# A change to a kernel

A Trainium2 kernel in raw Bass. Each change is traced through the code before it is run; then its result is given, and at the end why.

## The inputs

From the reference program:

~~~python
D_MODEL = 1024
BATCH = 1
SEQ = 256
DEPTH = 2
N_A = DEPTH // 2
N_B = DEPTH - N_A
N_META = 16
POOL_WINDOWS = (2, 4, 8, 16)
N_POOL_GROUPS = len(POOL_WINDOWS)
POOL_GROUP_DIM = D_MODEL // N_POOL_GROUPS
MAX_WINDOW = max(POOL_WINDOWS)
N_HEADS = 8
QK_NOPE_DIM = 128
QK_ROPE_DIM = 64
V_HEAD_DIM = 128
Q_LORA_RANK = 384
KV_LORA_RANK = 256
ROPE_THETA = 10000.0
ATTN_SCALE = (QK_NOPE_DIM + QK_ROPE_DIM) ** -0.5
Q_BLOCK = 128
N_EXPERT_GROUPS = 4
EXPERTS_PER_GROUP = 8
N_EXPERTS = N_EXPERT_GROUPS * EXPERTS_PER_GROUP
TOP_K_IN_GROUP = 2
D_EXPERT = 256
MOE_GROUP_ROWS = 256
RMS_EPS = 1e-6
NEG_INF = -1e30
D_FF = 2816
NORM_EPS = 1e-6
NSA_HEADS = 8
NSA_KV_HEADS = 2
NSA_GROUP = NSA_HEADS // NSA_KV_HEADS
NSA_HEAD_DIM = 64
CMP_BLOCK = 32
CMP_STRIDE = 16
SEL_BLOCK = 64
SEL_TOPK = 16
WINDOW = 512
FORCE_SCORE = 1e4
SSD_HEADS = 16
SSD_HEAD_DIM = 64
SSD_D_INNER = SSD_HEADS * SSD_HEAD_DIM
SSD_GROUPS = 2
SSD_STATE = 128
SSD_CONV = 4
SSD_CHUNK = 128
SSD_NORM_EPS = 1e-5
def setup_inputs(seed=0):
    out = dict(first_inputs(seed))
    for name, value in second_inputs(seed + 1).items():
        if name != "x":
            out[name + "_2"] = value
    return out
def setup_inputs(seed=0):
    import zlib
    import numpy as np
    out = dict(_drawn_inputs(seed))
    spreads = {}
    factors = {'b_q_norm': 3.362,
     'router_g_bias': 3.202,
     'a_cmp_pe_k_2': 191.128,
     'a_cmp_pe_v_2': 8.0,
     'c_w1_2': 8.0,
     'c_w2_2': 8.0,
     'c_ln_b_2': 5.739,
     'c_k_k_2': 7.438}
    for name, (base, spread) in spreads.items():
        noise = np.random.default_rng([zlib.crc32(name.encode()), seed]).standard_normal(out[name].shape)
        drawn = base * np.exp(spread * noise) if base else spread * noise
        out[name] = __import__('jax').numpy.asarray(drawn.astype(out[name].dtype))
    for name, factor in factors.items():
        out[name] = (out[name] * factor).astype(out[name].dtype)
    return out
~~~

## The kernel

This version passes the check below. Parts that the changes do not touch are left out, as marked.

~~~python
import math
from contextlib import ExitStack
import numpy as np
import concourse.bass as bass
from concourse import mybir
F32 = mybir.dt.float32
F32R = mybir.dt.float32r
ALU = mybir.AluOpType
ACT = mybir.ActivationFunctionType
AX = mybir.AxisListType.X
P = 128
D = 1024
KT = D // P
SEQ = 256
N_META = 16
L1 = SEQ + N_META
Q_TILES_1 = [(0, 128), (128, 128), (256, 16)]
# ... lines 18 to 23 stand in the diff
ROPE = 64
V_DIM = 128
Q_LORA = 384
# ... lines 27 to 33 left out
CAP = 32
# ... lines 35 to 39 left out
CMP_BLOCK = 32
CMP_STRIDE = 16
N_CMP = (SEQ - CMP_BLOCK) // CMP_STRIDE + 1
# ... lines 43 to 51 left out
RC = 32
N_RC = SEQ // RC
QW = D // 4
RW_HEAD_AT = [8 * (f // 4) + 4 * par + f % 4 for f in range(KT) for par in range(2)]
# ... lines 56 to 74 stand in the diff
    c[:, C_ID:C_ID + P] = np.eye(P)
    c[:, C_ONE:C_ONE + P] = 1.0
    c[:, C_CAUSAL:C_CAUSAL + P] = np.where(p[None, :] <= p[:, None], 0.0, NEG)
    c[:, C_TRI:C_TRI + P] = p[:, None] <= p[None, :]
    for m in range(P):
        if m % 64 < 32:
# ... lines 81 to 87 stand in the diff
    c[:, C_SIN:C_SIN + L1] = np.sin(ang)
    for i in range(2):
        for n in range(N_CMP):
            c[:, C_CMPM + i * (N_CMP + 1) + n] = (n * CMP_STRIDE + CMP_BLOCK - 1) <= (p + i * P)
    tc = np.arange(RC)
    c[:, C_RWK:C_RWK + RC] = (p[:, None] % RC) < tc[None, :]
    c[:, C_RWK + RC:C_RWK + 2 * RC] = (p[:, None] % RC) <= tc[None, :]
    c[:, C_IOTA:C_IOTA + 8] = 8.0 - np.arange(8)
    c[:, C_HSEL:C_HSEL + 2] = (p[:, None] // 64) == np.arange(2)[None, :]
    c[:, C_TWO:C_QUART] = p[:, None] % 64 == np.arange(N_GROUPS + N_EXP)[None, :]
    c[:, C_QUART] = p % 32 == 0
    c[:, C_SLOT:C_SLOT + CAP] = 1 + np.arange(CAP)
    c[:, C_SINH:C_SINH + L1] = np.where(p[:, None] % 64 < 32, -1.0, 1.0) * c[:, C_SIN:C_SIN + L1]
    c[:, C_QUAD:C_QUAD + 4] = p[:, None] // CAP == np.arange(4)[None, :]
    c[:, C_TAIL:C_TAIL + N_META] = np.where(np.arange(N_META)[None, :] <= p[:, None] % 32 - 16, 0.0, NEG)
    return c
# ... lines 104 to 219 left out
    feed_forward("ffn2_1")
    return plan
# ... lines 222 to 228 stand in the diff
    a["rows"], a["rows_rest"] = rows[0:SEQ].reshape(-1), rows[SEQ:].reshape(-1)
    for name, w in matrix_sources(i).items():
# ... lines 231 to 239 left out
    rows = np.concatenate([np.asarray(i[n]).reshape(-1) for n in ("b_dt_bias_2", "b_a_log_2", "b_d_skip_2", "b_norm_w_2")])
    a["ssd_rows"] = np.broadcast_to(rows[None], (P, len(rows))).reshape(-1)
    rows = np.stack([np.asarray(i[n]).reshape(-1)[RW_QUADS].reshape(4, QW) for n in ("c_ln_g_2", "c_ln_b_2")], axis=1)
    a["ln_rows"] = np.repeat(rows, RC, axis=0).reshape(-1)
# ... lines 244 to 254 left out
class Signal:
    def __init__(self, nc, name):
        self.sem = nc.alloc_semaphore(name)
        self.given = self.base = 0
# ... lines 259 to 261 left out
    def at(self, n):
        return self.sem, self.base + n
    def one(self):
        self.given += 1
        return self.sem, 1
    def dma(self):
        self.given += 16
        return self.sem, 16
    def now(self):
        return self.sem, self.given
class Stream:
    def __init__(self, nc, ins):
# ... lines 274 to 276 left out
        self.units, at = [], {}
# ... lines 278 to 280 left out
        for name in at:
            size = 0
            for _, i, rows, n in sorted(u for u in self.units if u[0] == name):
                at[name].append(ins[name][size:size + rows * n].rearrange("(p n) -> p n", p=rows))
                size += rows * n
        self.sources = [at[name][i] for name, i, _, _ in self.units]
        self.assign()
# ... lines 288 to 293 stand in the diff
        for u, (name, _, _, _) in enumerate(self.units):
            if name.startswith("router"):
# ... lines 296 to 312 left out
    def buf(self, u):
        _, _, rows, n = self.units[u]
        if self.slot[u] < SLOTS:
            return self.W[0:rows, self.slot[u], 0:n]
# ... lines 317 to 322 stand in the diff
    def advance_one(self, sp):
        u = self.issued
# ... lines 325 to 329 left out
            return False
        if self.before[u] is not None:
# ... lines 332 to 337 stand in the diff
    def advance(self, sp):
        while self.advance_one(sp):
            pass
class Core:
    def __init__(self, nc, ins):
        self.nc, self.ins = nc, ins
        self.signals, self.spare, self.stage, self.posts = {}, [], 0, 0
# ... lines 345 to 347 left out
        with nc.sbuf_tensor("rs", [P, 2, L1], F32) as self.rs:
            pass
        self.spread = nc.alloc_sbuf_tensor("spread", [P, 2, L1], F32R)
        self.cst = nc.alloc_sbuf_tensor("cst", [P, C_END], F32)
        self.vec = nc.alloc_sbuf_tensor("vec", [P, VEC_ROWS], F32)
        self.stream = Stream(nc, ins)
        self.ps = nc.alloc_psum_tensor("ps", [P, 8, 512], F32)
# ... lines 355 to 359 left out
    def sig(self, name):
        if name not in self.signals:
            self.signals[name] = self.spare.pop() if self.spare else Signal(self.nc, name)
        return self.signals[name].begin()
# ... lines 364 to 369 stand in the diff
    def fullest(self, engine, count):
        return engine.value_load(count[0:1, 0:1], min_val=0, max_val=L1)
    def con(self, at, n=P):
        return self.cst[:, at:at + n]
    def col(self, name, i=0, n=1):
        at = VEC_AT[name] + i
        return self.vec[:, at:at + n]
def link(eng, signal, instruction):
    instruction.then_inc(*signal.one())
    eng.wait_ge(*signal.now())
# ... lines 380 to 382 left out
        self.name, self.x, self.store, self.T, self.token_tiles, self.by, self.after, self.onto = name, x, store, T, tiles, by, after, onto
# ... lines 384 to 390 left out
class Linears:
    def __init__(self, K, group):
        self.K, self.group = K, group
        self.loads = [(g, b) for g in group for b in range(len(g.loads))]
    def run(self, before, banks=8):
        K, nc, S = self.K, self.K.nc, self.K.stream
        made = K.sig("lin_made")
        stored = {"vector": K.sig("lin_stored_v"), "scalar": K.sig("lin_stored_s")}
        units = [S.take(g.name, b) for g, b in self.loads]
# ... lines 400 to 403 left out
        given = {"vector": 0, "scalar": 0}
# ... lines 405 to 462 left out
def pool_mixer(K):
    nc, I, S = K.nc, K.ins, K.stream
    gt = KT // POOL_G
    band_unit, w_unit = S.take("pool_band"), S.take("pool_w")
    with ExitStack() as ctx:
        def sb(name, shape):
            return ctx.enter_context(nc.sbuf_tensor(name, shape, F32))
        rest, st = sb("pool_rest", [N_META, D]), sb("pool_st", [P, 3, 3])
        scaled_band = sb("pool_scaled_band", [P, POOL_G * (2 * REACH + N_META)])
        flat = lambda b: b[:].rearrange("p k t -> p (k t)")
# ... lines 473 to 478 stand in the diff
        wg = S.buf(w_unit).rearrange("p (a n) -> p a n", n=gt * P)
        head, tail, vec_in, given = K.sig("rows_head"), K.sig("rows_tail"), K.sig("vec_given"), K.sig("rows_given")
        eps_set, squared_a, squared_v, rooted, inverse = (K.sig(n) for n in ("eps_set", "squared", "squared_v", "rooted", "inverse"))
        scaled, mixed, stored_a, stored_v, made = (K.sig(n) for n in ("scaled", "mixed", "tile_stored_a", "tile_stored", "tile_made"))
        S.free(band_unit, scaled.at(3))
# ... lines 484 to 486 left out
        def _(sp):
            sp.dma_start(rows[:, 0], I["rows"][0:P * D].rearrange("(p n) -> p n", p=P)).then_inc(*head.dma())
            sp.dma_start(rest[:], I["rows_rest"].rearrange("(p n) -> p n", p=N_META)).then_inc(*tail.dma())
            sp.dma_start(rows[:, 1], I["rows"][P * D:].rearrange("(p n) -> p n", p=P)).then_inc(*tail.dma())
            sp.dma_start(K.vec[:], I["vectors"].rearrange("(p n) -> p n", p=P)).then_inc(*vec_in.dma())
# ... lines 492 to 498 stand in the diff
        def _(pe):
            def mix(g):
                for m in range(gt):
# ... lines 502 to 508 left out
                    nc.tensor.matmul(out(SEQ, L1), rest[:, col], scaled_band[0:N_META, 2 * whole + g * N_META:2 * whole + (g + 1) * N_META],
                                     start=False, stop=True).then_inc(*mixed.one())
            def project(g):
                pe.wait_ge(*stored_a.at(g + 1))
                pe.wait_ge(*stored_v.at(g + 1))
                for m in range(gt):
                    for k in range(gt):
# ... lines 516 to 521 stand in the diff
            pe.wait_ge(*S.arrived(w_unit))
            project(0)
            for g in range(2, POOL_G):
# ... lines 525 to 528 left out
        def _(act):
            eps = K.eps[:, EPS.index(1e-6):EPS.index(1e-6) + 1]
            act.wait_ge(*eps_set.at(2))
            link(act, K.act_step, nc.scalar.activation(st[:, 2, 0:1], eps, ACT.Sqrt))
            act.wait_ge(*tail.at(32))
            for part, (n, x) in enumerate(((N_META, rest[:]), (P, rows[:, 1]))):
                link(act, K.act_step, nc.scalar.activation(junk[0:n, 1], x, ACT.Square, accum_out=st[0:n, 0, 2 - part:3 - part]))
            act.wait_ge(*squared_v.at(1))
            nc.scalar.activation(st[:, 1], st[:, 0], ACT.Sqrt, bias=eps, scale=1.0 / D).then_inc(*rooted.one())
            act.wait_ge(*inverse.at(1))
            act.wait_ge(*S.arrived(band_unit))
            n, at, width = parts[1]
            nc.scalar.activation(scaled_band[0:n, at:at + width], band[0:n, at:at + width], ACT.Copy, scale=st[0:n, 2, 1:2]).then_inc(*scaled.one())
# ... lines 542 to 544 left out
            for g in range(POOL_G):
                f = g * gt
                act.wait_ge(*mixed.at(f + 1))
# ... lines 548 to 553 stand in the diff
            nc.vector.memset(st[:, 0], 1.0).then_inc(*eps_set.one())
            dve.wait_ge(*eps_set.at(2))
            dve.wait_ge(*head.at(16))
            link(dve, K.dve_step, nc.vector.tensor_tensor(junk[:, 0], rows[:, 0], rows[:, 0], ALU.mult))
            nc.vector.reduce_sum(st[:, 0, 0:1], junk[:, 0], AX).then_inc(*squared_v.one())
# ... lines 559 to 562 left out
            for i in (0, 2):
                n, at, width = parts[i]
                nc.vector.tensor_scalar(scaled_band[0:n, at:at + width], band[0:n, at:at + width], st[0:n, 2, i:i + 1], None, ALU.mult).then_inc(*scaled.one())
            dve.wait_ge(*vec_in.at(16))
            nc.vector.tensor_tensor(K.first_gain[:], K.col("final_norm", 0, KT), K.col("norm_gains_2", 0, KT), ALU.mult)
            def store(g):
                f = g * gt + 1
                dve.wait_ge(*mixed.at(f + 1))
# ... lines 571 to 576 left out
            for g in range(POOL_G):
                store(g)
                if g == 1:
                    dve.wait_ge(*given.now())
                if g >= 2:
# ... lines 582 to 588 stand in the diff
    link(dve, K.dve_step, nc.vector.tensor_tensor(score, mask, iota, ALU.mult))
    link(dve, K.dve_step, nc.vector.reduce_max(top, score, AX))
    link(dve, K.dve_step, nc.vector.tensor_tensor(mask, score, top.to_broadcast([P, 3, n]), ALU.is_equal))
REST = 32 + N_META
def moe(K, layer, gain):
    nc, S = K.nc, K.stream
    with ExitStack() as ctx:
        def sb(name, shape, dt=F32):
            return ctx.enter_context(nc.sbuf_tensor(f"{name}_{layer}", shape, dt))
        gate, pos = sb("gate", [P, 3, N_EXP]), sb("pos", [P, 3, N_EXP])
        count = sb("count", [1, 1], mybir.dt.int32)
        with nc.sbuf_tensor(f"x_all_{layer}", [P, KT + 1, L1], F32) as x_all:
            pass
        xhl, xr = sb("x_hl", [P, 2, 2, D], F32R), sb("xr", [REST, D], F32R)
# ... lines 603 to 607 left out
        counted, placed, priced = K.sig("counted"), K.sig("pos_ready"), K.sig("gates_ready")
# ... lines 609 to 660 left out
def route(K, layer, room, gain, small, gate, pos, count, x, counted, placed, priced, x_taken, xl_made):
    nc, S_ = K.nc, K.stream
    nr = N_GROUPS + N_EXP
    xh, xl, xr = x
# ... lines 665 to 669 left out
    logits, biased = K.sig("logits"), K.sig("biased")
    scaled, squared, summed, rooted = K.sig("scaled"), K.sig("squared"), K.sig("summed"), K.sig("rooted")
# ... lines 672 to 674 left out
    rest_cleared = K.sig("rest_cleared")
# ... lines 676 to 678 left out
    def tensor(pe):
        pe.wait_ge(*S_.arrived(unit))
        for k in range(KT):
            pe.wait_ge(*scaled.at(k + 1))
            g = 64 * (k % 2)
            mm = nc.tensor.matmul(K.ps[g:g + 64, 6, 0:L1], wr[:, k], K.xn[:, k], start=k < 2, stop=k >= KT - 2, tile_position=(0, g))
        mm.then_inc(*logits.one())
        for k in range(KT):
            pe.wait_ge(*squared.at(k + 1))
            g = 32 * (k % 4)
            mm = nc.tensor.matmul(K.ps[g:g + 32, 7, 0:L1], K.con(C_ONE, 32), K.sq[:, k], start=k < 4, stop=k >= KT - 4, tile_position=(0, g))
        mm.then_inc(*summed.one())
        def turn(n):
            half, i = divmod(n, 3)
            t0, tn = Q_TILES_1[i]
            for k in range(4):
                mm = nc.tensor.transpose(K.ps[0:tn, n, k * P:(k + 1) * P], K.xn[:, 4 * half + k, t0:t0 + tn], K.con(C_ID))
# ... lines 696 to 698 left out
        for i, (t0, tn) in enumerate(Q_TILES_1):
            mm = nc.tensor.matmul(K.ps[0:tn, 7, AT + i:AT + i + 1], sums[:, t0:t0 + tn], K.con(C_QUART, 1), start=True, stop=True)
        mm.then_inc(*by_tokens.one())
        pe.wait_ge(*logits_out.at(1))
        for i, (t0, tn) in enumerate(Q_TILES_1):
            mm = nc.tensor.matmul(K.ps[0:tn, 6, AT + i * nr:AT + (i + 1) * nr], lgT[:, t0:t0 + tn], K.con(C_TWO, nr), start=True, stop=True)
# ... lines 705 to 710 stand in the diff
        for i in range(3):
            for j in range(i + 1):
                kn_ = Q_TILES_1[j][1]
# ... lines 714 to 719 stand in the diff
            tn = Q_TILES_1[i][1]
            to = (xh[:, i] if i < 2 else xr[0:N_META])[:, half * 512:(half + 1) * 512]
# ... lines 722 to 728 left out
        eps = EPS.index(1e-6)
        nc.scalar.activation(small[:, 0:2, 20:21].rearrange("p i a -> p (i a)"), K.ps[:, 7, AT:AT + 2], ACT.Sqrt, bias=K.eps[:, eps:eps + 1], scale=1.0 / D)
        nc.scalar.activation(small[0:N_META, 2, 20:21], K.ps[0:N_META, 7, AT + 2:AT + 3], ACT.Sqrt, bias=K.eps[0:N_META, eps:eps + 1],
                             scale=1.0 / D).then_inc(*rooted.one())
        act.wait_ge(*inverse.at(1))
        act.wait_ge(*rest_cleared.at(1))
# ... lines 735 to 744 left out
    def vector(dve, choose_first, copy_first, copy_second, copy_last):
        def do(ins):
            link(dve, K.dve_step, ins)
        v = nc.vector
        S = lambda a, b: small[:, :, a:b]
        groups = lambda ap: ap.rearrange("p t (g e) -> p t g e", g=N_GROUPS)
        of_group = S(12, 16).rearrange("p t (g e) -> p t g e", e=1).to_broadcast([P, 3, N_GROUPS, PER_GROUP])
# ... lines 752 to 758 stand in the diff
        v.tensor_copy(lgT, K.ps[:, 6, 0:L1]).then_inc(*logits_out.one())
        dve.wait_ge(*rooted.at(1))
# ... lines 761 to 767 left out
        last.then_inc(*biased.one())
        dve.wait_ge(*biased.now())
        G = lg[:, :, 0:N_GROUPS]
        do(v.reduce_max(S(8, 9), G, AX))
        v.tensor_tensor(S(0, 4), G, S(8, 9).to_broadcast([P, 3, 4]), ALU.subtract).then_inc(*ex.one())
        do(v.tensor_tensor(S(12, 16), G, S(8, 9).to_broadcast([P, 3, 4]), ALU.is_equal))
# ... lines 774 to 799 left out
        v.tensor_tensor(pos[:], K.ps[:, 7, 0:3 * N_EXP].rearrange("p (t e) -> p t e", t=3), mask, ALU.mult).then_inc(*placed.one())
        dve.wait_ge(*placed.at(1))
# ... lines 802 to 820 left out
def experts_in_slots(K, layer, ctx, xs, gate, pos, x, placed, x_taken, xl_made, xn_free, gu, dn, gu_done, dn_done):
    nc, S = K.nc, K.stream
    ET = D_EXP // P
    xh, xl, xr = x
    def sb(name, shape, dt=F32):
        return ctx.enter_context(nc.sbuf_tensor(f"{name}_{layer}", shape, dt))
# ... lines 827 to 839 left out
    def tensor(pe, first=False):
        def gather(i, half, parts=(0, 1, 2)):
# ... lines 842 to 852 left out
            for t in parts:
# ... lines 854 to 856 left out
                else:
                    nc.tensor.matmul(to, selr[:, i % 2], xr[:, f], start=False, stop=True).then_inc(x_made.sem, 1)
# ... lines 859 to 972 left out
    def scalar(act):
# ... lines 974 to 984 left out
        nc.scalar.copy(of_quad[:, 0:1], K.con(C_QUAD, 1)).then_inc(xn_free.sem, 1)
        act.wait_ge(*xn_free.at(1))
        for k in range(KT):
# ... lines 988 to 992 left out
            nc.scalar.copy(of_quad[:, k % 4:k % 4 + 1], K.con(C_QUAD, 1)).then_inc(gu_done.sem, 1)
# ... lines 994 to 1010 left out
    def vector(dve, first=""):
# ... lines 1012 to 1024 left out
        def price(i):
            dve.wait_ge(spread_taken.sem, i + 1)
            v.tensor_tensor(of_quad[:], of_quad[:], K.con(C_QUAD, 4), ALU.mult).then_inc(gate_ready.sem, 1)
# ... lines 1028 to 1167 left out
def store_tokens(K, post, out):
    nc = K.nc
    saved = K.sig("out_saved")
    with nc.Block() as block:
        @block.sync
        def _(sp):
            for k in range(0, KT, 2):
                sp.wait_ge(*post.updated.at(k + 2))
                sp.dma_start(out[:, k:k + 2], K.h[:, k:k + 2, 0:SEQ]).then_inc(*saved.dma())
# ... lines 1177 to 1184 left out
def mla(K, slots):
    nc = K.nc
    with ExitStack() as ctx:
# ... lines 1188 to 1190 left out
        def sb(label, shape):
            return ctx.enter_context(nc.sbuf_tensor(label, shape, F32R))
# ... lines 1193 to 1199 left out
def project_heads(K, oT, units, first_parts):
# ... lines 1201 to 1203 left out
    with ExitStack() as ctx:
        def sb(label, shape):
            return ctx.enter_context(nc.sbuf_tensor(label, shape, F32R))
# ... lines 1207 to 1259 left out
def mla_heads(K, oT, passing, first_parts):
    nc, S = K.nc, K.stream
    units = [("head", h) for h in range(4)] + [("tail", 0)] + [("head", h) for h in range(4, 8)] + [("tail", 1)]
# ... lines 1263 to 1267 left out
    with ExitStack() as ctx:
        def sb(name, shape):
            return ctx.enter_context(nc.sbuf_tensor(name, shape, F32))
# ... lines 1271 to 1280 left out
        rs = K.rs[:, 1]
        dkv, dq = [S.take("dkv", j) for j in range(2)], [S.take("dq", j) for j in range(2)]
# ... lines 1283 to 1316 left out
        def _(pe):
# ... lines 1318 to 1325 left out
            def fill(f):
# ... lines 1327 to 1329 left out
                bank, h = 6 + f % 2, 2 * p + i
# ... lines 1331 to 1340 left out
                else:
                    pe.wait_ge(*S.arrived(uq[p]))
                    at = {"qn": i * P, "qa": 2 * P, "qb": 3 * P}[what]
                    for k in range(3):
                        mm = nc.tensor.matmul(K.ps[:, bank, 0:L1], S.buf(uq[p])[:, k * 512 + at:k * 512 + at + P], cqn[:, k], start=k == 0, stop=k == 2)
# ... lines 1346 to 1348 left out
            down(dkv, 0, hk, 0).then_inc(*c_made.one())
            down(dkv, 1, hk, 1).then_inc(*c_made.one())
            pe.wait_ge(*sq_added.at(3))
            nc.tensor.matmul(K.ps[:, 7, 0:L1], K.con(C_ONE), K.sq[:, 0], start=True, stop=True).then_inc(*summed.one())
            down(dkv, 2, hk, 2).then_inc(*c_made.one())
            pe.wait_ge(*hq_made.at(1))
            down(dq, 0, hq, 3).then_inc(*q_made.one())
            pe.wait_ge(*csq_made.at(1))
# ... lines 1357 to 1362 stand in the diff
            pe.wait_ge(*kr_made.at(1))
            fill(0)
            fill(1)
            pe.wait_ge(*qsq_made.at(1))
            nc.tensor.matmul(K.ps[:, 0, 0:L1], K.con(C_ONE), lsq[:, 0], start=True, stop=True).then_inc(*q_summed.one())
# ... lines 1368 to 1451 left out
        def _(act):
            def root(summed, bank, scale, to, made):
                act.wait_ge(*summed.at(1))
                nc.scalar.activation(to, K.ps[:, bank, 0:L1], ACT.Sqrt, bias=K.eps[:, 0:1], scale=scale).then_inc(*made.one())
            def store(f):
# ... lines 1457 to 1460 left out
                bank, h = 6 + f % 2, 2 * p + i
# ... lines 1462 to 1476 left out
            for u in range(n + 1):
# ... lines 1478 to 1488 left out
                if u >= 1:
# ... lines 1490 to 1495 left out
                    else:
                        nc.scalar.copy(PT[:, w % 2, 0:2 * P], K.ps[:, 2 + w % 2, 0:2 * P])
                        last = nc.scalar.copy(PT[0:N_META, w % 2, 2 * P:W], K.ps[0:N_META, 2 + w % 2, 2 * P:W])
# ... lines 1499 to 1508 left out
            nc.scalar.copy(l3h[:], S.buf(wo[3])[:, 0:FIRST * 256]).then_inc(*w_high.one())
        @block.vector
# ... lines 1511 to 1516 stand in the diff
                dve.wait_ge(*root_made.at(1))
                do(vv.reciprocal(latr[:, 1], latr[:, 0]))
                for k in range(dst.shape[1]):
                    last = vv.scalar_tensor_tensor(out=dst[:, k], in0=src[:, k], scalar=K.col(gain, k), in1=latr[:, 1], op0=ALU.mult, op1=ALU.mult)
                return last
            def rotated(p):
                f = tiles.index((p, "qa", 0))
# ... lines 1524 to 1615 left out
class PostNorm:
    def __init__(self, K, gain, factor, rows_at=4):
        self.K, self.gain, self.grow, self.rows_at = K, gain, factor ** -2, rows_at
        K.posts += 1
        sig = lambda name: K.sig(f"post_{name}_{K.posts % 2}")
# ... lines 1621 to 1623 left out
        self.y = K.sq[:].rearrange("p k t -> p (k t)")[:, 0:2 * D].rearrange("p (t n) -> p t n", t=2)
        self.junk = K.xn[:].rearrange("p k t -> p (k t)")[:, 0:2 * D].rearrange("p (t n) -> p t n", t=2)
        self.base = K.h
    def bank(self, t):
        return self.K.ps[:, self.rows_at + 2 * t:self.rows_at + 2 * t + 2, :]
    def turned_tile(self, k):
        return self.K.ps[:, 4 - self.rows_at + k // 2, k % 2 * SEQ:(k % 2 + 1) * SEQ]
    def turn(self, pe, t):
        nc, K = self.K.nc, self.K
        pe.wait_ge(*self.scaled_v.at(t + 1))
        pe.wait_ge(*self.scaled_a.at(t + 1))
        for k in range(KT):
# ... lines 1636 to 1641 stand in the diff
        for t in range(2):
            act.wait_ge(*self.made.at(t + 1))
            link(act, K.act_step, nc.scalar.activation(self.junk[:, t].rearrange("p (b n) -> p b n", b=2), self.bank(t), ACT.Square, accum_out=self.ss[:, 0, t:t + 1]))
            nc.scalar.activation(self.ss[:, 1, t:t + 1], self.ss[:, 0, t:t + 1], ACT.Sqrt, bias=K.eps[:, eps:eps + 1],
                                 scale=self.grow / D).then_inc(*self.squared.one())
            act.wait_ge(*self.inverse.at(t + 1))
            nc.scalar.activation(self.y[:, t, 512:], self.bank(t)[:, 1], ACT.Copy, scale=self.ss[:, 2, t:t + 1]).then_inc(*self.scaled_a.one())
    def vector(self, dve):
        nc, K = self.K.nc, self.K
        for t in range(2):
# ... lines 1652 to 1654 left out
            nc.vector.tensor_scalar(self.y[:, t, 0:512], self.bank(t)[:, 0], self.ss[:, 2, t:t + 1], None, ALU.mult).then_inc(*self.scaled_v.one())
    def update(self, dve, k):
        nc, K = self.K.nc, self.K
# ... lines 1658 to 1660 left out
class AfterPost:
    def __init__(self, K, post):
        self.K, self.post, self.free_at, self.eps = K, post, post.rows_at, 1e-6
# ... lines 1664 to 1667 left out
    def src(self, k):
# ... lines 1669 to 1685 left out
class AfterExperts:
    def __init__(self, K):
        self.K, self.free_at, self.eps = K, 0, 1e-12
# ... lines 1689 to 1695 left out
    def src(self, k):
# ... lines 1697 to 1703 left out
    def late_tensor(self, pe, added, bank):
        K, nc = self.K, self.K.nc
        pe.wait_ge(*added)
        pe.wait_ge(*self.added.at(3))
        nc.tensor.matmul(bank, K.con(C_ONE), self.sq[:, 0, 0:SEQ], start=True, stop=True).then_inc(*self.summed.one())
    def late_scalar(self, act, n, bank):
        K, nc = self.K, self.K.nc
        if 4 <= n < 4 + KT:
            nc.scalar.activation(self.sq[:, n - 4, 0:SEQ], self.src(n - 4), ACT.Square).then_inc(*self.squared.one())
        if n == len(FF_ORDER):
            act.wait_ge(*self.summed.at(1))
            nc.scalar.activation(K.rs[:, 0, 0:SEQ], bank, ACT.Sqrt, bias=K.eps[:, 0:1], scale=1.0 / D).then_inc(*self.rooted.one())
    def late_vector(self, dve, n):
        K, nc = self.K, self.K.nc
# ... lines 1718 to 1732 left out
class NormAfterPost:
    def __init__(self, K, post, gain, X):
        self.K, self.post, self.gain, self.X = K, post, gain, X
# ... lines 1736 to 1740 left out
        K, nc = self.K, self.K.nc
# ... lines 1742 to 1746 left out
    def scalar(self, act):
        K, nc = self.K, self.K.nc
# ... lines 1749 to 1752 left out
        nc.scalar.activation(K.rs[:, 0, 0:SEQ], self.total(), ACT.Sqrt, bias=K.eps[:, 0:1], scale=1.0 / D).then_inc(*self.rooted.one())
    def root(self, dve, between=None):
        K, nc = self.K, self.K.nc
# ... lines 1756 to 1763 left out
        K, nc = self.K, self.K.nc
# ... lines 1765 to 1770 left out
def ffn(K, name, g_in, g_out, entry):
# ... lines 1772 to 1776 left out
    with ExitStack() as ctx:
        def sb(label, shape, dt=F32):
            return ctx.enter_context(nc.sbuf_tensor(f"{label}_{K.next()}", shape, dt))
# ... lines 1780 to 1786 left out
        rs = K.rs[:, 1, 0:SEQ]
# ... lines 1788 to 1790 left out
        low_copied, added, scaled, silu_made, product, hid_high, hid_made = (
# ... lines 1792 to 1798 left out
        units = [S.take(f"{name}_{what}", i) for what, i in FF_ORDER]
# ... lines 1800 to 1808 left out
        def _(pe):
# ... lines 1810 to 1814 left out
            def gate_up_first():
# ... lines 1816 to 1823 left out
                for b in range(2):
# ... lines 1825 to 1829 left out
                    if b == 0:
                        pe.wait_ge(*summed.at(3))
                        nc.tensor.matmul(total, K.con(C_ONE), sq[:, 0], start=True, stop=True).then_inc(*totalled.one())
# ... lines 1833 to 1884 left out
        def _(act):
# ... lines 1886 to 1891 left out
            def round_tokens(k):
                if entry.ready(k):
                    act.wait_ge(*entry.ready(k))
                nc.scalar.activation(XH[:, k], entry.src(k), ACT.Copy, scale=entry.gain(g_in, k)).then_inc(*x_high.one())
# ... lines 1896 to 1905 left out
            def silu(b):
                act.wait_ge(*scaled.at(b + 1))
# ... lines 1908 to 1917 left out
            nc.scalar.activation(K.rs[:, 0, 0:SEQ], total, ACT.Sqrt, bias=K.eps[:, root_eps:root_eps + 1], scale=1.0 / D).then_inc(*rooted.one())
# ... lines 1919 to 1933 left out
        def _(dve):
# ... lines 1935 to 1945 left out
            def scale(b):
                dve.wait_ge(*added.at(b + 1))
                nc.vector.tensor_tensor(z[:, b % 2], z[:, b % 2], K.rs[:, 1:2, 0:SEQ].to_broadcast([P, 2, SEQ]), ALU.mult).then_inc(*scaled.one())
            def times(b):
# ... lines 1950 to 1994 left out
def nsa_ssd(K, post, gain, post_gain):
    nc = K.nc
    X = K.xn[:, :, 0:SEQ]
    with ExitStack() as outer:
        joined = outer.enter_context(nc.sbuf_tensor("joined", [P, 2, 512 + SSD_INNER], F32))
        with ExitStack() as ctx:
            def sb(name, shape):
                return ctx.enter_context(nc.sbuf_tensor(name, shape, F32))
# ... lines 2003 to 2015 left out
def project_tokens(K, post, gain, X, qkv, tv):
# ... lines 2017 to 2020 left out
    bank = lambda n: banks[n % 7]
    total, by_token = K.ps[:, turned, 0:SEQ], K.ps[:, turned, SEQ:SEQ + 2]
    with ExitStack() as ctx:
        def sb(name, shape, dt=F32R):
            return ctx.enter_context(nc.sbuf_tensor(name, shape, dt))
# ... lines 2026 to 2114 left out
        def _(act):
# ... lines 2116 to 2141 left out
            nc.scalar.activation(K.rs[:, 0, 0:SEQ], total, ACT.Sqrt, bias=K.eps[:, 0:1], scale=1.0 / D).then_inc(*rooted.one())
# ... lines 2143 to 2149 left out
        def _(dve):
# ... lines 2151 to 2160 left out
            def store(m):
                dve.wait_ge(*made.at(m + 1))
                v.tensor_tensor(qkv[:, m], K.ps[:, bank(m), 0:SEQ], K.rs[:, 1, 0:SEQ], ALU.mult).then_inc(*stored.one())
# ... lines 2164 to 2194 left out
def branches(K, X, qkv, tv, xbc, z, cv, rows, dta, acs, joined):
    nc, S = K.nc, K.stream
    scale = HD ** -0.5
    NT = XBC // P
# ... lines 2199 to 2203 left out
    units = [(b, v, g) for b in range(2) for v in range(NSA_KV) for g in range(NSA_GROUP)]
# ... lines 2205 to 2208 left out
    fills = NT + 8
    with ExitStack() as ctx:
        def sb(name, shape):
            return ctx.enter_context(nc.sbuf_tensor(name, shape, F32))
# ... lines 2213 to 2236 left out
        fill_made, fill_taken = K.sig("fill_made"), K.sig("fill_taken")
# ... lines 2238 to 2249 left out
        def _(pe):
            def fill(i):
# ... lines 2252 to 2254 left out
                if i >= 2:
                    pe.wait_ge(*fill_taken.at(i - 1))
# ... lines 2257 to 2263 left out
            def rotate(i):
                nc.tensor.matmul(K.ps[:, i % 6, 0:SEQ], K.con(C_ROT), qkv[:, rope_in[i]], start=True, stop=True).then_inc(*rot_made.one())
# ... lines 2266 to 2283 left out
            def decay_sums():
# ... lines 2285 to 2287 left out
                nc.tensor.matmul(K.ps[:, 4, 32:48], K.con(C_ONE), dta[:, 0], start=True, stop=True).then_inc(*acs_made.one())
# ... lines 2289 to 2328 left out
            for u in range(n + 2):
                if u < n:
# ... lines 2331 to 2336 left out
                    for t, lo, hi in parts:
                        mm = nc.tensor.matmul(K.ps[:, u % 2, lo:hi], roped[R, g, t * P:(t + 1) * P], roped[R, 5 + b, 0:hi - lo], start=True, stop=True)
# ... lines 2339 to 2344 stand in the diff
                    if w >= 2:
                        pe.wait_ge(*t_taken.at(w - 1))
                    for j in range(3):
                        mm = nc.tensor.transpose(K.ps[:, 2 + w % 2, j * P:(j + 1) * P], Pr[:, w % 3, j * P:(j + 1) * P], K.con(C_ID))
# ... lines 2349 to 2360 left out
        def _(act):
            def store(i):
# ... lines 2363 to 2365 left out
                nc.scalar.copy(to, K.ps[:, 6 + odd, 0:SEQ]).then_inc(*fill_taken.one())
# ... lines 2367 to 2377 left out
            nc.scalar.activation(hidden[:], K.ps[:, 0:2, 0:N_CMP], ACT.Silu).then_inc(*cmp_silu.one())
# ... lines 2379 to 2403 left out
        def _(dve):
# ... lines 2405 to 2414 left out
            def conv(c):
                cw = lambda tap: K.col("b_conv_w_2", tap * NT + c)
                dve.wait_ge(*fill_taken.at(c + 1))
# ... lines 2418 to 2450 left out
            v.tensor_copy(vC[:], K.ps[0:N_CMP, 3, 0:2 * HD].rearrange("n (v d) -> n v d", v=2)).then_inc(*cmp_taken.one())
# ... lines 2452 to 2475 left out
            v.tensor_tensor(both(pc[:]), both(pc[:]), both(pst[:, :, :, 1:2]).to_broadcast([P, 16, N_CMP]), ALU.mult).then_inc(*far_ready.one())
# ... lines 2477 to 2511 left out
def ssd_chunks(K, cv, z, dt, dta, acs, row, normw, joined, name, gain):
# ... lines 2513 to 2517 left out
    units = [(c, g, q) for c in range(2) for g in range(SSD_GROUPS) for q in range(2)]
    n = len(units)
    with ExitStack() as ctx:
        def sb(name, shape):
            return ctx.enter_context(nc.sbuf_tensor(name, shape, F32))
        def rounded(label, shape):
            return ctx.enter_context(nc.sbuf_tensor(f"{label}_{K.next()}", shape, F32R))
        xs, junk, ms = sb("ssd_xs", [P, 2, SSD_INNER]), sb("ssd_junk", [P, 512]), sb("ssd_ms", [P, 2, SSD_GROUPS, 2])
        with ExitStack() as inner:
            def sbi(name, shape):
                return inner.enter_context(nc.sbuf_tensor(name, shape, F32))
# ... lines 2529 to 2698 left out
        def _(dve):
# ... lines 2700 to 2711 left out
            def weigh(u):
                c, g, q = units[u]
                dve.wait_ge(*e_made.at(u + 1))
                v.tensor_tensor(seg[:, u % 3], seg[:, u % 3], cb[:, c, g:g + 1].to_broadcast([P, 4, P]), ALU.mult).then_inc(*ready.one())
# ... lines 2716 to 2795 left out
def rwkv(K, post, gain, post_gain):
# ... lines 2797 to 2799 left out
    with ExitStack() as ctx:
        def sb(name, shape):
            return ctx.enter_context(nc.sbuf_tensor(name, shape, F32))
# ... lines 2803 to 2806 left out
        with ExitStack() as inner:
            def sbi(name, shape):
                return inner.enter_context(nc.sbuf_tensor(name, shape, F32))
# ... lines 2810 to 2834 left out
def rwkv_factors(K, norm, r, k, sg, a, kk, ar, cl, low, mix_v, mix_r):
# ... lines 2836 to 2841 left out
    with ExitStack() as ctx:
        inv = ctx.enter_context(nc.sbuf_tensor("rw_inv", [P, 2, 2 * KT], F32))
        mixed = ctx.enter_context(nc.sbuf_tensor("rw_mix", [P, 2, KT, SEQ], F32))
# ... lines 2845 to 2925 left out
        def _(act):
# ... lines 2927 to 2944 left out
            nc.scalar.activation(K.rs[0:64, 0, 0:SEQ], K.ps[0:64, 4, 0:SEQ], ACT.Tanh).then_inc(*lora_taken.one())
            nc.scalar.copy(K.rs[64:128, 1, 0:SEQ], K.ps[64:128, 4, 0:SEQ]).then_inc(*lora_taken.one())
# ... lines 2947 to 2954 left out
            nc.scalar.copy(cl[:], ch(c2)[:, :, :, RC - 1]).then_inc(*cexp.one())
# ... lines 2956 to 2962 left out
        def _(dve):
# ... lines 2964 to 2974 left out
            def apply_mu():
                dve.wait_ge(*S.arrived(first))
                plain = S.buf(first).rearrange("p (k j c) -> p k j c", k=KT, j=2)
# ... lines 2978 to 3039 left out
def rwkv_inverse(K, bt, kt, rk, kend, ar, bp, kp, sc, mix_v, v, g, wv, rows, kv, turned, nv, room, room2):
    nc, S = K.nc, K.stream
    bend = K.sq[:, :, 0:SEQ]
    with ExitStack() as ctx:
# ... lines 3044 to 3046 left out
        plain = room2[:, RC * RC:RC * RC + D + 16].rearrange("p (q n) -> p q n", q=4)
# ... lines 3048 to 3065 left out
        def _(pe):
# ... lines 3067 to 3098 left out
            def ends(n):
                src = (bend, kend)[n // 4]
# ... lines 3101 to 3337 left out
def rwkv_output(K, y, low, g, rows, tmp, name, gain):
    nc, S = K.nc, K.stream
    half_c, half_n = N_RC // 2, 2 * N_RC
    with ExitStack() as ctx:
        def rounded(label, shape):
            return ctx.enter_context(nc.sbuf_tensor(f"{label}_{K.next()}", shape, F32R))
# ... lines 3344 to 3351 left out
        units = [S.take(name, u) for u in range(KT // 2)]
# ... lines 3353 to 3360 left out
        bank = lambda m: K.ps[:, 6 + m if m < 2 else m - 2]
# ... lines 3362 to 3512 left out
def token_model_kernel(nc, ins, out):
    K = Core(nc, ins)
    first_block(K)
# ... lines 3516 to 3521 stand in the diff
        moe(K, 0, K.col("ffn_norm", 0, KT))
# ... lines 3523 to 3529 stand in the diff
       "w_gate", "w_up", "w_down", "final_norm", "norm_gains_2", "ffn1_w_gate_2", "ffn1_w_up_2", "ffn1_w_down_2",
       "ffn2_w_gate_2", "ffn2_w_up_2", "ffn2_w_down_2", "ab_w_in_2", "a_cmp_pe_k_2", "a_cmp_w1_k_2", "a_cmp_w2_k_2",
# ... lines 3532 to 3535 left out
def kernel(**inputs):
# ... lines 3537 to 3540 left out
    ins = {n[3:]: nc.dram_tensor(n, a.shape, F32, kind="ExternalInput").ap() for n, a in arrays.items()}
    out = nc.dram_tensor("out", (P, KT, SEQ), F32, kind="ExternalOutput").ap()
    token_model_kernel(nc, ins, out)
    result = run_bass_kernel_spmd(nc, [arrays], core_ids=[0])
    return np.ascontiguousarray(np.asarray(result.results[0]["out"]).transpose(2, 1, 0)).reshape(1, SEQ, D)
~~~

## The check

Each version is built for the chip and then run in the instruction-level simulator with its race detector on. The run must end, and the outputs must be finite and agree with the reference within bounds. A version can fail by a data race, a semaphore race, a deadlock, NaN or inf, wrong values, a read of memory that it has not written, or a refusal by the build. The simulator fills memory that was never written with NaN and refuses most reads of bytes that still belong to an earlier tile.

## Change 1, to the kernel above

~~~diff
--- before.py
+++ after.py
@@ -18,6 +18,7 @@
 NEG = -1e30
 EPS = [1e-6, 1e-5, 64e-5, 4e-6, 1e-12]
 POOL_G = 4
+WARM = 5
 POOL_WINDOWS = (2, 4, 8, 16)
 HEADS = 8
 NOPE = 128
@@ -56,19 +57,21 @@
 RW_COLS = [h * HD + d for h in RW_HEAD_AT for d in range(HD)]
 RW_QUADS = [(4 * g + q) * HD + d for q in range(4) for g in range(4) for d in range(HD)]
 GATE_LORA = 160
-C_ID, C_ONE, C_CAUSAL, C_TRI, C_ROT, C_HEAD = 0, 128, 256, 384, 512, 640
-C_COS, C_SIN = 768, 768 + L1
-C_CMPM = C_SIN + L1
-C_RWK = C_CMPM + 2 * (N_CMP + 1)
-C_IOTA = C_RWK + 2 * RC
+C_ID, C_ONE, C_TRI = 0, P, 2 * P
+C_IOTA = 3 * P
 C_HSEL = C_IOTA + 8
 C_TWO = C_HSEL + 2
 C_QUART = C_TWO + N_GROUPS + N_EXP
 C_SLOT = C_QUART + 1
-C_SINH = C_SLOT + CAP
-C_TAIL = C_SINH + L1
-C_QUAD = C_TAIL + N_META
-C_END = C_QUAD + 4
+C_QUAD = C_SLOT + CAP
+C_LATE = C_QUAD + 4
+C_CAUSAL, C_ROT = C_LATE, C_LATE + P
+C_COS = C_ROT + P
+C_SIN, C_SINH = C_COS + L1, C_COS + 2 * L1
+C_CMPM = C_SINH + L1
+C_RWK = C_CMPM + 2 * (N_CMP + 1)
+C_TAIL = C_RWK + 2 * RC
+C_END = C_TAIL + N_META
 def constants():
     c = np.zeros((P, C_END), np.float32)
     p = np.arange(P)
@@ -81,7 +84,6 @@
             c[m + 32, C_ROT + m] = -1.0
         else:
             c[m - 32, C_ROT + m] = 1.0
-    c[:, C_HEAD:C_HEAD + P] = (p[:, None] // 64) == (p[None, :] // 64)
     inv = (np.float32(10000.0) ** (-np.arange(0, ROPE, 2, dtype=np.float32) / np.float32(ROPE))).astype(np.float32)
     ang = (np.arange(L1, dtype=np.float32)[None, :] * inv[p % 32][:, None]).astype(np.float32)
     c[:, C_COS:C_COS + L1] = np.cos(ang)
@@ -222,7 +224,7 @@
 def layout(i):
     a = {"h0": np.concatenate([i["meta_tokens"], i["x"][0]], axis=0).T.reshape(KT, P, L1).transpose(1, 0, 2).reshape(-1),
          "vectors": np.concatenate([np.asarray(i[n]).reshape(-1)[RW_COLS if n in BY_RW_COLS else slice(None)].reshape(-1, P) for n, _ in VECTORS]).T.reshape(-1),
-         "constants": constants().reshape(-1),
+         "constants": constants()[:, 0:C_LATE].reshape(-1), "constants_late": constants()[:, C_LATE:].reshape(-1),
          "pool_w": np.asarray(i["a_w"][0]).reshape(POOL_G, KT // POOL_G, P, -1).transpose(2, 0, 1, 3).reshape(-1),
          "pool_band": pool_band().reshape(-1)}
     rows = np.concatenate([i["meta_tokens"], i["x"][0]], axis=0)
@@ -288,6 +290,7 @@
         self.issued = self.taken = 0
         self.freed_by = {}
         self.extra, self.borrowed = [], []
+        self.aside = {}
     def assign(self):
         self.slot, self.before, self.turn = [], [], []
         used, turns = [s - SLOTS for s in range(SLOTS)], [0] * (SLOTS + EXTRA + BORROWED)
@@ -317,6 +320,8 @@
         if self.slot[u] < SLOTS + EXTRA:
             return self.extra[self.slot[u] - SLOTS][0:rows, 0:n]
         return self.borrowed[self.slot[u] - SLOTS - EXTRA][0][0:rows, 0:n]
+    def ahead_of(self, name, dst, src, signal):
+        self.aside[[u[0] for u in self.units].index(name)] = dst, src, signal
     def lend(self, ctx, label, n):
         more = ctx.enter_context(self.nc.sbuf_tensor(label, [P, n, UNIT], F32, side="right"))
         self.extra += [more[:, j] for j in range(n)]
@@ -332,6 +337,9 @@
             sp.wait_ge(*self.freed_by[self.before[u]])
         elif self.slot[u] >= SLOTS + EXTRA:
             sp.wait_ge(*self.borrowed[self.slot[u] - SLOTS - EXTRA][1])
+        if u in self.aside:
+            dst, src, signal = self.aside[u]
+            sp.dma_start(dst, src).then_inc(*signal.dma())
         sp.dma_start(self.buf(u), self.sources[u]).then_inc(self.loaded[self.slot[u]], 16)
         self.issued += 1
         return True
@@ -364,6 +372,9 @@
     def retire(self, *names):
         for name in names:
             self.spare.append(self.signals.pop(name))
+    def keep_busy(self, bank, times, width=512):
+        for _ in range(times):
+            self.nc.tensor.matmul(self.ps[:, bank, 0:width], self.con(C_ID), self.cst[:, 0:width], start=True, stop=True)
     def next(self):
         self.stage += 1
         return self.stage
@@ -473,6 +484,7 @@
         rows = flat(K.xn)[:, 0:2 * D].rearrange("p (i n) -> p i n", i=2)
         junk = flat(K.sq)[:, 0:2 * D].rearrange("p (i n) -> p i n", i=2)
         pooled = K.sq
+        plain, filled = K.rs[:].rearrange("p i t -> p (i t)"), K.sig("plain_filled")
         whole, edge = POOL_G * REACH, POOL_G * N_META
         parts = [(P, 0, whole), (P, whole, whole), (N_META, 2 * whole, edge)]
         band = S.buf(band_unit)
@@ -492,7 +504,7 @@
             for _ in range(2):
                 S.advance_one(sp)
             sp.dma_start(K.h[:].rearrange("p k t -> p (k t)"), I["h0"].rearrange("(p n) -> p n", p=P)).then_inc(*given.dma())
-            sp.dma_start(K.cst[:], I["constants"].rearrange("(p n) -> p n", p=P)).then_inc(*given.dma())
+            sp.dma_start(K.cst[:, 0:C_LATE], I["constants"].rearrange("(p n) -> p n", p=P)).then_inc(*given.dma())
             S.advance(sp)
             sp.wait_ge(*given.now())
         @block.tensor
@@ -516,6 +528,9 @@
                         mm = nc.tensor.matmul(K.ps[:, g * gt + m, 0:L1], wg[:, g * gt + k, m * P:(m + 1) * P], pooled[:, g * gt + k],
                                               start=k == 0, stop=k == gt - 1)
                     mm.then_inc(*made.one())
+            pe.wait_ge(*filled.at(1))
+            for _ in range(WARM):
+                nc.tensor.matmul(K.ps[:, 7], plain[:, 0:P], plain[:, 0:512], start=True, stop=True)
             pe.wait_ge(*scaled.at(3))
             mix(0)
             mix(1)
@@ -548,6 +563,7 @@
                 nc.scalar.activation(pooled[:, f], K.ps[:, f, 0:L1], ACT.Copy, scale=K.col("a_norm", f)).then_inc(*stored_a.one())
         @block.vector
         def _(dve):
+            nc.vector.memset(plain[:, 0:512], 1.0).then_inc(*filled.one())
             for i, e in enumerate(EPS):
                 last = nc.vector.memset(K.eps[:, i:i + 1], e)
             last.then_inc(*eps_set.one())
@@ -582,7 +598,7 @@
                     add(g - 2)
             add(POOL_G - 2)
             add(POOL_G - 1)
-        K.retire("rows_head", "rows_tail", "vec_given", "eps_set", "mixed", "tile_stored_a")
+        K.retire("plain_filled", "rows_head", "rows_tail", "vec_given", "eps_set", "mixed", "tile_stored_a")
 def first_of(dve, K, mask, score, top):
     nc, n = K.nc, mask.shape[2]
     iota = K.con(C_IOTA + 8 - n, n).rearrange("p (a n) -> p a n", a=1).to_broadcast([P, 3, n])
@@ -705,6 +721,8 @@
         mm.then_inc(*by_tokens.one())
         for n in range(1, 6):
             turn(n)
+        pe.wait_ge(*biased.at(1))
+        K.keep_busy(6, 4)
         pe.wait_ge(*chosen.at(1))
         for j, (t0, kn_) in enumerate(Q_TILES_1):
             mm = nc.tensor.matmul(K.ps[0:1, 7, 3 * N_EXP:4 * N_EXP], K.cst[0:kn_, C_ONE:C_ONE + 1], mask[0:kn_, j], start=j == 0, stop=j == 2)
@@ -714,6 +732,7 @@
                 before = K.cst[0:kn_, C_TRI:C_TRI + P] if j == i else K.cst[0:kn_, C_ONE:C_ONE + P]
                 mm = nc.tensor.matmul(K.ps[:, 7, i * N_EXP:(i + 1) * N_EXP], before, mask[0:kn_, j], start=j == 0, stop=j == i)
         mm.then_inc(*found.one())
+        K.keep_busy(6, 2)
     def scalar(act):
         def take(n):
             half, i = divmod(n, 3)
@@ -752,7 +771,7 @@
         in_group = lambda a: S(a, a + PER_GROUP).rearrange("p t (g e) -> p t g e", g=1).to_broadcast([P, 3, N_GROUPS, PER_GROUP])
         for k in range(KT):
             v.tensor_scalar(K.xn[:, k], K.h[:, k], gain[:, k:k + 1], None, ALU.mult).then_inc(*scaled.one())
-        v.tensor_scalar(xr[:], K.cst[0:REST, 0:D], 0.0, None, ALU.mult).then_inc(*rest_cleared.one())
+        v.tensor_scalar(xr[:].rearrange("p (k n) -> p k n", n=P), K.cst[0:REST, 0:P].rearrange("p (k n) -> p k n", k=1).to_broadcast([REST, KT, P]), 0.0, None, ALU.mult).then_inc(*rest_cleared.one())
         do(v.memset(small[:], 1.0))
         do(v.memset(lg, 0.0))
         dve.wait_ge(*logits.at(1))
@@ -1357,6 +1376,7 @@
             nc.tensor.matmul(K.ps[:, 6, 0:L1], K.con(C_ONE), lsq[:, 0], start=True, stop=True).then_inc(*lat_summed.one())
             down(dq, 1, hq, 4).then_inc(*q_made.one())
             pe.wait_ge(*c_stored.at(3))
+            pe.wait_ge(*K.signals["late_constants"].at(16))
             nc.tensor.matmul(K.ps[:, 7, 0:L1], K.con(C_ROT), c[:, 2], start=True, stop=True).then_inc(*rot_made.one())
             down(dq, 2, hq, 5).then_inc(*q_made.one())
             pe.wait_ge(*cn_made.at(1))
@@ -1511,6 +1531,7 @@
         def _(dve):
             vv = nc.vector
             do = lambda ins: link(dve, K.dve_step, ins)
+            dve.wait_ge(*K.signals["late_constants"].at(16))
             causal = K.cst[:, C_CAUSAL:C_CAUSAL + P]
             cos, sin, sin_by_half = (K.cst[:, at:at + L1] for at in (C_COS, C_SIN, C_SINH))
             def normed(dst, src, root_made, gain):
@@ -1636,6 +1657,7 @@
             mm = nc.tensor.transpose(self.turned_tile(k)[:, t * P:(t + 1) * P], self.y[:, t, k * P:(k + 1) * P], K.con(C_ID))
             if t == 1 and k % 2 == 1:
                 mm.then_inc(*self.turned.one())
+        K.keep_busy(self.rows_at + 2 * t, 2 if t == 0 else 1, 256 if t else 512)
     def scalar(self, act):
         nc, K = self.K.nc, self.K
         eps = EPS.index(self.grow * 1e-6)
@@ -2339,6 +2361,10 @@
                     mm.then_inc(*s_made.one())
                 if 8 + u < fills:
                     fill(8 + u)
+                else:
+                    if 8 + u == fills:
+                        pe.wait_ge(*fill_taken.at(fills))
+                    K.keep_busy(6, 1)
                 if 1 <= u <= n:
                     w = u - 1
                     pe.wait_ge(*e_made.at(w + 1))
@@ -3516,6 +3542,8 @@
     post = second_block(K)
     store_tokens(K, post, out)
 def first_block(K):
+    late = K.sig("late_constants")
+    K.stream.ahead_of("dkv", K.cst[:, C_LATE:], K.ins["constants_late"].rearrange("(p n) -> p n", p=P), late)
     with ExitStack() as slots:
         K.stream.lend(slots, "w_extra_0", EARLY["router_0"])
         pool_mixer(K)
@@ -3523,7 +3551,7 @@
     with ExitStack() as slots:
         mla(K, slots)
         moe(K, 1, K.col("ffn_norm", KT, KT))
-    K.retire("experts_gu_done", "experts_dn_done", "logits", "biased", "scaled", "squared_v", "placed")
+    K.retire("late_constants", "experts_gu_done", "experts_dn_done", "logits", "biased", "scaled", "squared_v", "placed")
     K.retire("xn_free", "x_taken", "counted", "pos_ready", "gates_ready", "xl_made", "chosen", "rest_cleared")
 INS = ["x", "meta_tokens", "a_norm", "a_w", "a_scale", "b_norm", "b_w_dq", "b_q_norm", "b_w_uq", "b_w_o", "kv_norm",
        "w_dkv", "kv_lat_norm", "w_uk", "w_uv", "ffn_norm", "router_g", "router_g_bias", "router_e", "router_e_bias",
~~~

### Trace

1. The diff, hunk by hunk.
- `WARM = 5` is a new number.
- The constant columns are reordered. `C_HEAD` goes, `C_LATE` splits the table, and the DRAM side becomes `constants` plus `constants_late`.
- `Stream` gets `aside` and `ahead_of`: one more DMA on SP in front of the first unit of a name.
- `keep_busy(bank, times, width=512)` issues matmuls that read `con(C_ID)` and `cst[:, 0:width]`.
- `pool_mixer`: `plain` (over `K.rs`), signal `plain_filled`, five matmuls into bank 7, and the constants DMA narrowed to `0:C_LATE`.
- `route`: `keep_busy(6, 4)` after `biased`, `keep_busy(6, 2)` after `found`, and the `xr` clearing reads columns 0:128 by broadcast.
- `mla_heads`: PE and DVE wait for `late_constants` at 16.
- `PostNorm.turn`: `keep_busy` into bank `rows_at + 2t`, width 512 and then 256.
- `branches`: `keep_busy(6, 1)` once the fills are over.
- `first_block`: `late_constants` is registered ahead of `dkv` and retired at the end.

2. The column numbers. `C_ID, C_ONE, C_TRI = 0, P, 2 * P` gives 0, 128, 256, and `C_IOTA` = 384. `C_HSEL` = 392 and `C_TWO` = 394. With 4 groups and 32 experts, `C_QUART` = 394 + 36 = 430. `C_SLOT` = 431, `C_QUAD` = 431 + 32 = 463, `C_LATE` = 467. Then `C_CAUSAL` = 467, `C_ROT` = 595, `C_COS` = 723, `C_SIN` = 995, `C_SINH` = 1267, `C_CMPM` = 1539. The two tables are adjacent and do not overlap. The DMA `K.cst[:, 0:C_LATE]` writes 467 columns and the late one writes 467 to `C_END`. Host slices `[:, 0:C_LATE]` and `[:, C_LATE:]` have the same shapes. The layout agrees with itself.

3. The pool warm-up. `plain` is `K.rs` flattened, 2 * 272 = 544 columns. `nc.vector.memset(plain[:, 0:512], 1.0).then_inc(*filled.one())` writes 512, and PE waits `filled.at(1)` before reading `plain[:, 0:P]` and `plain[:, 0:512]`. All bytes read are written. Output is 512 fp32, one bank. Bank 7 is later the mix output for f = 7, on the same engine, and the Trainium skill's TensorE page says matmuls complete in program order. A later start=True overwrites. The printed readers wait on `mixed`, which follows. This closes.

4. Early readers of the constants. Which of them touch a column at or above 467 before the late DMA? The old `xr` clearing read `K.cst[0:REST, 0:D]`, 1024 columns. The new operand is columns 0:128 repeated 8 times, with output viewed `[REST, 8, 128]`; the step 0 is on a source. `C_TRI`, `C_ONE`, `C_TWO`, `C_QUART`, `C_SLOT` and `C_QUAD` all end at or below 467. These close.

5. `keep_busy` itself. Its moving operand is `self.cst[:, 0:width]` with width 512 by default. Columns 467 to 511 are 45 columns of the late part, the head of `C_CAUSAL`. Does any call with width 512 run before the late DMA has landed? `route` calls `K.keep_busy(6, 4)` behind only `pe.wait_ge(*biased.at(1))`, then `K.keep_busy(6, 2)`. Neither waits for `late_constants`.

6. When are columns 467 onward written? The only writer is `sp.dma_start(dst, src).then_inc(*signal.dma())` in `advance_one`, when `u` is the first `dkv` unit. `first_block` runs `pool_mixer`, then `moe(K, 0, ...)`, then `mla`. Units are issued strictly in stream order, and `mla_heads` takes `dkv` after layer 0's router and expert units. The plan is left out, so the exact position rests on this use order. One expert has 3 * 1024 * 256 * 4 bytes = 3,145,728, which is 24,576 bytes per partition. Thirty-two of them need 786,432 bytes per partition against 224 KiB in a partition, as the SBUF page of the Trainium skill has it. So SP cannot reach `dkv` until many expert slots have been freed.

7. Could the DMA still come before the `route` matmuls? Expert slots are freed by the use of weights in `experts_in_slots`, whose gathers need `sel` data built from `pos`. `pos` comes from `v.tensor_tensor(pos[:], K.ps[:, 7, ...], mask, ALU.mult)`, after `found`. The first `keep_busy(6, 4)` stands before `chosen` and before `found` on PE. So `dkv`, and the late DMA with it, is issued after those matmuls. The write is behind the read by this chain, so the first event is not a race with a concurrent write. It is a read of bytes that nobody has written.

8. Were those bytes written by something else? `cst` is `nc.alloc_sbuf_tensor("cst", [P, C_END], F32)`, its own allocation, made at the start of `Core`. The aliasing `rs`/`spread` pair closes before it. The old DMA filled `K.cst[:]` whole; the new one fills only 467 columns. No printed line writes columns 467:512 before `dkv`. They hold the simulator's fill, NaN. The matmul with the identity puts NaN into bank 6, columns 467 to 511, of every partition.

9. Is the junk consumed? Bank 6 logits at `AT` are read before `biased`, and the bank's later accumulations would begin with start=True. The final output may well not depend on it. That does not remove the read of unwritten memory, which is itself a failure.

10. The waits in `mla_heads`. `K.signals["late_constants"].at(16)` matches one DMA increment of 16. The late DMA precedes `dkv` on SP, and PE needs `dkv` anyway, so no new cycle appears. `C_ROT` is read after PE's wait; `causal`, `cos` and `sin` after DVE's. The signal is created once before and retired after `moe(K, 1, ...)`. This closes.

11. `PostNorm.turn`. `bank(t)` is read by ACT and DVE before `scaled_a` and `scaled_v` reach t + 1, and PE waits on both, so overwriting `rows_at + 2t` comes after the reads. The turned tiles stand in banks `4 - rows_at + k // 2`, which are others. Such calls come after layer 0's mixture of experts, so the late columns are there. This closes.

12. `branches`. With XBC of 1536, NT = 12 and `fills` = 20. At u = 0 to 11 `fill(8 + u)` runs; at u = 12 PE waits `fill_taken.at(20)`, given by the last store, and then writes bank 6. For u = 13 to 17 nothing of the fills remains in bank 6. Constants landed long before. This closes.

13. Weighing. The waits, banks and reordered columns close. The certain fault is `keep_busy` with width 512 against `C_LATE` = 467, met first in layer 0's `route` on every schedule, since the late DMA is behind the expert units. It shows as a read of never-written SBUF, whose fill is NaN. The alternative label is NaN on the way, by the same cause. The forecast is a read of unwritten memory in `cst` columns 467 to 511.

Verdict before the run: it reads memory that it has not written, or goes out of bounds (chance of passing: 8 in 100).

### Result

The version read memory that it had not written, or went out of bounds.

~~~text
RuntimeError: Attempt to read data for sbuf tensor cst (id: 11) accessed memory that's partially uninitialized
~~~

## Trying a fix

Steps 5 to 8 found it: the partly uninitialized `cst` is the moving operand `self.cst[:, 0:width]`, 512 wide in layer 0's `route`, against 467 written columns. The default width must end inside the early table; `C_IOTA`, 384, covers identity, ones and triangle.

~~~diff
--- before.py
+++ after.py
@@ -373,5 +373,5 @@
         for name in names:
             self.spare.append(self.signals.pop(name))
-    def keep_busy(self, bank, times, width=512):
+    def keep_busy(self, bank, times, width=C_IOTA):
         for _ in range(times):
             self.nc.tensor.matmul(self.ps[:, bank, 0:width], self.con(C_ID), self.cst[:, 0:width], start=True, stop=True)
~~~

Both `route` calls and the one in `branches` now read columns 0 to 383, which the early DMA fills. `PostNorm.turn` keeps its explicit 512, but runs after PE has waited for `late_constants`. A narrower write into bank 6 adds no hazard. The remaining risk is a second fault hidden behind the first: a left-out reader of late columns, or a left-out use of bank 6 beside `keep_busy`. Chance of passing: 83 in 100.

The patched version passed the check.

The run confirms that a default width of 384 removes the refused read; the patched version was not run on a chip. The patch cures the fault and gives up 128 columns of filler in each matmul at the default width. That the default width "must end inside the early table" is too strong: an explicit narrower width at the two calls in `route` would also do. The message names no instruction, and the place of `PostNorm.turn` rests on left-out lines. Its explicit 512 still depends on the late DMA.

## Why change 1 failed

The rule comes from the check: a version can fail by a read of memory that it has not written, and here the matmul's moving operand is such a read. Before the change, one DMA filled all of `K.cst[:]` in `pool_mixer`, whose SP block ends with `sp.wait_ge(*given.now())`, and the printed readers after that block have no wait of their own for that DMA.

On a chip, the product goes to bank 6 as filler. The printed later matmuls into that bank use start=True or start on their first pass, but some uses of bank 6 in `moe` are left out. Bytes never written would be whatever SBUF held, so harm looks unlikely, yet the printed lines do not settle it; not run.

The trace in hindsight. The forecast was right. Step 5 decided it, with step 8, which found no other writer.

Step 12's counts of 12 and 20 rest on an `XBC` of 1536, whose definition in the kernel is left out; the reference dimensions support it, since 1024 + 2 * 2 * 128 is 1536. The wait `pe.wait_ge(*fill_taken.at(fills))` orders the first filler there behind the last fill's store.

Steps 6 and 7 lean on the left-out plan and on left-out lines of `experts_in_slots` for when `dkv` is issued. The result agrees with them: some bytes of `cst` were still unwritten at a read, and the patched version, which only narrows the default width, passed. Step 8's NaN did not come to show, since the checker refused the read itself. Step 11's ground is too weak: a place after layer 0's experts does not show that the late DMA has landed; PE's wait in `mla_heads`, ahead of those calls on the same engine, does.

To carry over. When a change splits one load into an early and a late part, compare the widest slice of every reader, default arguments of new helpers included, with the early part's end, and find the wait for the late part in front of each reader that goes past it.
